# A change to a kernel

A Trainium2 kernel in Tile for eight cores. Each change is traced through the code before it is run; then its result is given, and at the end why.

## The inputs

From the reference program:

~~~python
D_MODEL = 1024
BATCH = 1
SEQ = 256
DEPTH = 2
CHUNK = 64
MIX_WIDTH = D_MODEL
RWKV_HEADS = 8
RWKV_HEAD_DIM = 64
RWKV_WIDTH = RWKV_HEADS * RWKV_HEAD_DIM
DECAY_LORA = 64
ICL_LORA = 64
GATE_LORA = 128
RWKV_IN = 3 * RWKV_WIDTH + DECAY_LORA + ICL_LORA + GATE_LORA
RET_HEADS = 4
RET_QK_DIM = 64
RET_V_DIM = 128
RET_QK_WIDTH = RET_HEADS * RET_QK_DIM
RET_V_WIDTH = RET_HEADS * RET_V_DIM
RET_IN = 2 * RET_QK_WIDTH + 2 * RET_V_WIDTH
PROJ_WIDTH = RWKV_IN + RET_IN
D_FF = 2816
ROPE_BASE = 10000.0
NORM_EPS = 1e-6
LN_X_EPS = 64e-5
kernel_name = "hybrid_rwkv7_retnet_macaron_trunk"
_drawn_inputs = setup_float32
def setup_float32(seed: int = 0) -> dict:
    key = jax.random.key(0)
    ks = jax.random.split(key, 32)
    f32 = jnp.float32
    def nrm(k, shape, scale):
        return jax.random.normal(k, shape, f32) * scale
    decay_speed = -7.0 + 5.0 * jnp.linspace(0.0, 1.0, RWKV_WIDTH, dtype=f32) ** 0.85 + 0.5
    return {
        "x": nrm(ks[0], (BATCH, SEQ, D_MODEL), 1.0),
        "ffn1_norm": 1.0 + nrm(ks[1], (DEPTH, D_MODEL), 0.1),
        "ffn1_w_gate": nrm(ks[2], (DEPTH, D_MODEL, D_FF), D_MODEL ** -0.5),
        "ffn1_w_up": nrm(ks[3], (DEPTH, D_MODEL, D_FF), D_MODEL ** -0.5),
        "ffn1_w_down": nrm(ks[4], (DEPTH, D_FF, D_MODEL), D_FF ** -0.5),
        "mix_norm": 1.0 + nrm(ks[5], (DEPTH, D_MODEL), 0.1),
        "w_in": nrm(ks[6], (DEPTH, D_MODEL, PROJ_WIDTH), D_MODEL ** -0.5),
        "shift_mu": jax.random.uniform(ks[7], (DEPTH, RWKV_IN), f32),
        "w0": decay_speed[None, :] + nrm(ks[8], (DEPTH, RWKV_WIDTH), 0.1),
        "w_lora_up": nrm(ks[9], (DEPTH, DECAY_LORA, RWKV_WIDTH), 0.1),
        "a0": nrm(ks[10], (DEPTH, RWKV_WIDTH), 0.1),
        "a_lora_up": nrm(ks[11], (DEPTH, ICL_LORA, RWKV_WIDTH), 0.5 * ICL_LORA ** -0.5),
        "g_lora_up": nrm(ks[12], (DEPTH, GATE_LORA, RWKV_WIDTH), GATE_LORA ** -0.5),
        "k_k": 0.85 + nrm(ks[13], (DEPTH, RWKV_WIDTH), 0.05),
        "k_a": 1.0 + nrm(ks[14], (DEPTH, RWKV_WIDTH), 0.05),
        "r_k": nrm(ks[15], (DEPTH, RWKV_HEADS, RWKV_HEAD_DIM), 0.1),
        "ln_x_w": 1.0 + nrm(ks[16], (DEPTH, RWKV_WIDTH), 0.1),
        "ln_x_b": nrm(ks[17], (DEPTH, RWKV_WIDTH), 0.01),
        "w_out": nrm(ks[18], (DEPTH, MIX_WIDTH, D_MODEL), MIX_WIDTH ** -0.5),
        "ffn2_norm": 1.0 + nrm(ks[19], (DEPTH, D_MODEL), 0.1),
        "ffn2_w_gate": nrm(ks[20], (DEPTH, D_MODEL, D_FF), D_MODEL ** -0.5),
        "ffn2_w_up": nrm(ks[21], (DEPTH, D_MODEL, D_FF), D_MODEL ** -0.5),
        "ffn2_w_down": nrm(ks[22], (DEPTH, D_FF, D_MODEL), D_FF ** -0.5),
        "final_norm": 1.0 + nrm(ks[23], (D_MODEL,), 0.1),
    }
def setup_float32(seed=0):
    import zlib
    import numpy as np
    out = dict(_drawn_inputs(seed))
    spreads = {}
    factors = {'k_k': 3.041, 'ln_x_b': 8.0}
    for name, (base, spread) in spreads.items():
        noise = np.random.default_rng([zlib.crc32(name.encode()), seed]).standard_normal(out[name].shape)
        drawn = base * np.exp(spread * noise) if base else spread * noise
        out[name] = __import__('jax').numpy.asarray(drawn.astype(out[name].dtype))
    for name, factor in factors.items():
        out[name] = (out[name] * factor).astype(out[name].dtype)
    return out
def setup_inputs():
    return {k: jnp.asarray(v).astype(jnp.bfloat16) for k, v in setup_float32(0).items()}
~~~

## The kernel

This version passes the check below. Parts that the changes do not touch are left out, as marked.

~~~python
import math
import numpy as np
import ml_dtypes
import concourse.bass as bass
from concourse import mybir
BF = mybir.dt.bfloat16
F32 = mybir.dt.float32
A = mybir.AluOpType
AF = mybir.ActivationFunctionType
G = [list(range(8))]
AX = ("core_a", "core_b", "hbm")
CDEC = 0.5 * math.exp(-0.5)
def input_shard_spec():
    v = (None, AX)
    return {
        "ffn1_w_gate": (None, None, AX), "ffn1_w_up": (None, None, AX), "ffn1_w_down": (None, None, AX),
        "ffn2_w_gate": (None, None, AX), "ffn2_w_up": (None, None, AX), "ffn2_w_down": (None, None, AX),
        "w_out": (None, None, AX), "mix_norm": v, "ffn2_norm": v, "final_norm": (AX,),
        "w0": v, "a0": v, "k_k": v, "k_a": v, "ln_x_w": v, "ln_x_b": v, "r_k": (None, AX, None),
        "w_lora_up": (None, None, AX), "a_lora_up": (None, None, AX), "g_lora_up": (None, None, AX),
    }
def _consts():
# ... lines 23 to 26 left out
    eye = np.eye(128)
# ... lines 28 to 65 left out
    dec = np.zeros((4, 128, 384))
# ... lines 67 to 76 left out
    dec = dec.astype(np.float32).astype(ml_dtypes.bfloat16)
    return big, off, dec
def kernel(tc, ins, outs):
    nc = tc.nc
    with (
        tc.sbuf_pool(name="sb", bufs=1) as sb,
        tc.sbuf_pool(name="tmp", bufs=1) as tp,
        tc.psum_pool(name="ps", bufs=1) as pp,
        nc.allow_low_precision(reason="bf16 operands, fp32 accumulation"),
        tc.manual_schedule(engines={mybir.EngineType.Activation, mybir.EngineType.PE, mybir.EngineType.DVE,
                                    mybir.EngineType.Pool}),
    ):
        Kern(tc, ins, outs, sb, tp, pp).run()
class Kern:
    def __init__(self, tc, ins, outs, sb, tp, pp):
        self.tc, self.nc, self.ins, self.outs = tc, tc.nc, ins, outs
        self.sb, self.tp, self.pp = sb, tp, pp
    def ps(self, name):
        return self.pp.tile([128, 512], F32, name=name, tag="ps", bufs=4)
    def pl(self, name):
        return self.pp.tile([128, 512], F32, name=name, tag="lw", bufs=4)
    def mm(self, out, lhsT, rhs, start=True, stop=True):
        return self.nc.tensor.matmul(out, lhsT=lhsT, rhs=rhs, start=start, stop=stop, skip_group_check=True)
    def act(self, out, in_, f, **kw):
        return self.nc.scalar.activation(out, in_, f, **kw)
    def tt(self, out, a, b, op=A.mult):
        return self.nc.vector.tensor_tensor(out, a, b, op=op)
    def ts(self, out, a, s1, s2=None, op0=A.mult, op1=None):
        if op1 is None:
            return self.nc.vector.tensor_scalar(out, a, s1, None, op0=op0)
        return self.nc.vector.tensor_scalar(out, a, s1, s2, op0=op0, op1=op1)
    def stt(self, out, a, s, b, op0, op1):
        return self.nc.vector.scalar_tensor_tensor(out, a, s, b, op0=op0, op1=op1)
    def run(self):
        nc, sb, ins = self.nc, self.sb, self.ins
        sy, ac, gp = nc.sync, nc.scalar, nc.gpsimd
        big, self.off, dec = _consts()
        cdram = nc.inline_tensor(big, name="cbig")
        ddram = nc.inline_tensor(dec, name="cdec")
        nc.scalar.preload_act_table_set("silu_and_others")
        xin = sb.tile([128, 2, 1024], BF, name="xin", tag="io")
        for h in range(2):
            sy.dma_start(out=xin[:, h, :], in_=ins["x"][0][h * 128:(h + 1) * 128, :])
        self.cst = sb.tile([128, big.shape[1]], BF, name="cst")
        ac.dma_start(out=self.cst[:, 0:128], in_=cdram[:, 0:128])
        g1r = sb.tile([8, 128], BF, name="g1r")
        ac.dma_start(out=g1r[:], in_=ins["ffn1_norm"][0].rearrange("(k p) -> k p", p=128))
        self.lq = []
        wgu0 = self.load_gu(0, 1, step=2)
        self.ld(8, False)
        pid = sy.snap(sy.partition_id())
        self.pid = pid
        xo = sb.tile([128, 2, 128], BF, name="xo")
# ... lines 130 to 135 left out
        pr_ = sb.tile([24, 64], BF, name="prows")
        rows = [ins["w0"][:, :], ins["a0"][:, :], ins["k_k"][:, :], ins["k_a"][:, :], ins["r_k"][:, 0, :],
                ins["ln_x_w"][:, :], ins["ln_x_b"][:, :]]
        sm = []
        gr = sb.tile([7, 128], BF, name="gr")
        sm.append((gr[0:2, :], ins["mix_norm"][:, :]))
        sm.append((gr[2:4, :], ins["ffn2_norm"][:, :]))
        sm.append((gr[4:5, :], ins["ffn1_norm"][1][bass.ds(pid * 128, 128)].unsqueeze(0)))
        sm.append((gr[5:7, :], mu[:, 1664:1792]))
        for i, s in enumerate(rows):
            sm.append((pr_[2 * i:2 * i + 2, :], s))
        for i in range(2):
            sm.append((pr_[14 + 2 * i:16 + 2 * i, :], mu[:, 1536 + 64 * i:1600 + 64 * i]))
        for i, o in enumerate((512, 0, 1024)):
            sm.append((pr_[18 + 2 * i:20 + 2 * i, :], mu[:, bass.ds(o + pid * 64, 64)]))
        lwr = sb.tile([128, 2, 2, 128], BF, name="lwr")
        gp.memset(lwr[:], 0.0)
        for i, n in enumerate(("w_lora_up", "a_lora_up")):
            for h in range(2):
                pr = slice(h * 64, h * 64 + 64)
                sm.append((lwr[pr, :, i, pr], ins[n][:, :, :].rearrange("l k c -> k l c")))
        self.glu = sb.tile([128, 2, 64], BF, name="glu")
        sm.append((self.glu[:], ins["g_lora_up"][:, :, :].rearrange("l k c -> k l c")))
        self.dec = sb.tile([128, 384], BF, name="dec")
        sm.append((self.dec[:], ddram[bass.ds(pid // 2, 1), :, :].rearrange("o p c -> (o p) c")))
        big_ = [(self.cst[:, 128:], cdram[:, 128:])] + [None] * 9
        n = 0
        for bg in big_:
            for o_, i_ in sm[n:n + 3]:
                sy.dma_start(out=o_, in_=i_)
            n += 3
            if bg:
                sy.dma_start(out=bg[0], in_=bg[1])
            else:
                self.ld(1, False)
        self.fing = sb.tile([128, 128], BF, name="fing")
        self.epsn = sb.tile([128, 1], F32, name="epsn")
        gp.memset(self.epsn[:], 1e-6)
        self.epsx = sb.tile([128, 1], F32, name="epsx")
        gp.memset(self.epsx[:], 64e-5)
        self.lnh = sb.tile([128, 1], F32, name="lnh")
        gp.memset(self.lnh[:], math.log(0.5))
        self.ones = sb.tile([128, 128], F32, name="ones")
        gp.memset(self.ones[:], 1.0)
        self.oneb = sb.tile([8, 128], BF, name="oneb")
        gp.memset(self.oneb[:], 1.0)
        self.xg = [sb.tile([128, 8, 258], BF, name=f"xg{i}") for i in range(3)]
        for t in self.xg:
            gp.memset(t[:, :, 0:2], 0.0)
        self.xg = self.xg + self.xg
        self.ssq = {i: sb.tile([8, 514], BF, name=f"ssq{i}") for i in (1, 4)}
        self.sst = {i: [sb.tile([128, 8, 1], F32, name=f"sst{i}{h}") for h in range(2)] for i in (2, 3, 5)}
        self.mhalf = sb.tile([128, 1], F32, name="mhalf")
        gp.memset(self.mhalf[:], -0.5)
        self.deferred = []
        self.s1 = [sb.tile([1, 514], BF, name=f"s1{i}") for i in range(2)]
        for t in self.s1:
            gp.memset(t[:], 0.0)
        self.hb = [[sb.tile([128, 3, 128], BF, name=f"hb{j}{h}") for h in range(2)] for j in range(2)]
        for j in range(2):
            for h in range(2):
                gp.memset(self.hb[j][h][:, 1, :], 0.0)
        self.hall = [[(sb.tile([128, 8, 256], BF, name=f"hall{i}_{h}a"), sb.tile([128, 8, 128], BF, name=f"hall{i}_{h}b"))
                      for h in range(2)] for i in range(2)]
        self.hall = self.hall + self.hall
        self.mxr = [sb.tile([128, 8, 128], BF, name=f"mxr{i}") for i in range(2)]
        self.mxw = [sb.tile([128, 8, 128], BF, name=f"mxw{i}") for i in range(2)]
        self.fin = [sb.tile([128, 8, 65], F32, name=f"fin{h}") for h in range(2)]
# ... lines 204 to 211 left out
        self.xhi = sb.tile([128, 256], BF, name="xhi")
        self.xlo = sb.tile([128, 256], BF, name="xlo")
        gp.memset(self.xlo[:], 0.0)
        self.RB = sb.tile([128, 257], F32, name="RB")
        self.RQ = sb.tile([128, 256], F32, name="RQ")
        self.RT = sb.tile([128, 129], F32, name="RT")
# ... lines 218 to 242 left out
    def prep(self, gr):
        nc, sb = self.nc, self.sb
        eye = self.c("eye")
        p = self.ps("pprm")
        self.mm(p[:, 0:7], gr[:], eye[0:7, 0:7])
        self.gs = sb.tile([128, 7], F32, name="gs")
        self.ts(self.gs[:], p[:, 0:7], 1.0)
        self.mugd = self.gs[:, 5:7]
        for i in (0, 1, 4):
            self.ts(self.gs[:, i:i + 1], self.gs[:, i:i + 1], 0.5)
    def prep2(self, pr_, lwr):
        nc, sb = self.nc, self.sb
        eye = self.c("eye")
# ... lines 256 to 258 left out
        self.vec = v = sb.tile([128, 12, 2], F32, name="vec")
        self.ts(v[:], p2[:, 0:24].rearrange("p (i l) -> p i l", l=2), 1.0)
        self.vd = sb.tile([128, 6, 2], F32, name="vd")
# ... lines 262 to 266 left out
        self.lw = sb.tile([128, 2, 3, 128], BF, name="lw")
        self.brk = sb.tile([128, 2, 128], BF, name="brk")
        self.cen = sb.tile([128, 2, 2, 128], BF, name="cen2")
# ... lines 270 to 277 left out
    def c(self, k):
        a, b = self.off[k]
        return self.cst[:, a:b]
    def chunk(self, gate, out, in_):
        def go(gated):
            if gated and gate is not None:
                self.nc.gpsimd.memset(gate, 0.0)
            self.nc.sync.dma_start(out=out, in_=in_)
        self.lq.append(go)
    def ld(self, n, gated=True):
        for _ in range(min(n, len(self.lq))):
            self.lq.pop(0)(gated)
    def load_gu(self, l, w, step=4):
        t = self.sb.tile([128, 8 * 704 + 64], BF, name=f"wgu{l}{w}", tag="wgu", bufs=2)
        v = t[:, 0:5632].rearrange("p (k c) -> p k c", k=8)
        self.nc.gpsimd.memset(t[:, 5632:], 0.0)
        for k in range(0, 8, step):
            for i, n in enumerate(("gate", "up")):
                src = self.ins[f"ffn{w}_w_{n}"][l].rearrange("(k p) c -> p k c", p=128)
                o = k * 704 + i * 352
                self.chunk(t[0:1, o:o + 1], v[:, k:k + step, i * 352:(i + 1) * 352], src[:, k:k + step, :])
        return t
    def load_wd(self, l, w):
        t = self.sb.tile([128, 8, 3, 128], BF, name=f"wd{l}{w}", tag="wd", bufs=2)
        src = self.ins[f"ffn{w}_w_down"][l].rearrange("(r j) c -> r j c", r=8)
        for r in (0, 4):
            self.chunk(t[0:1, r, 0, 0:1], t[0:117, r:r + 4].rearrange("p r b c -> p r (b c)"),
                       src[r:r + 4, 0:351, :].rearrange("r (p b) c -> p r (b c)", b=3))
        self.chunk(None, t[117:118, :, 0, :], src[:, 351:352, :].rearrange("r o c -> o r c"))
        return t
    def load_win(self, l):
        pid = self.pid
        t = self.sb.tile([128, 8, 768], BF, name=f"win{l}", tag="win", bufs=2)
        src = self.ins["w_in"][l].rearrange("(k p) c -> p k c", p=128)
        hd = pid // 2
        def dm(o, n, s):
            self.chunk(t[0:1, 0, o:o + 1], t[:, :, o:o + n], src[:, :, s])
# ... lines 315 to 323 left out
    def load_wo(self, l):
        w = self.sb.tile([128, 8, 128], BF, name=f"wow{l}", tag="wow", bufs=2)
        r = self.sb.tile([128, 8, 128], BF, name=f"wor{l}", tag="wor", bufs=2)
        src = self.ins["w_out"][l]
        for h in range(2):
            pr = slice(h * 64, h * 64 + 64)
            self.chunk(w[h * 64:h * 64 + 1, 0, 0:1], w[pr], src[0:512, :].rearrange("(r q) d -> q r d", q=64))
            self.chunk(r[h * 64:h * 64 + 1, 0, 0:1], r[pr], src[512:1024, :].rearrange("(r q) d -> q r d", q=64))
        return w, r
    def bcast(self, dst, src, pat):
        cc = self.cc
        sem = cc.sems[self.nsem]
        self.nsem += 1
        inc = cc.remote_dma_broadcast_einops(dst, src, remote_sem=sem, repeat=pat)
        cc.wait_inc(sem, inc, acquire=[dst])
    def startup(self, xin, xo, g1r):
        nc, sb = self.nc, self.sb
        ident = self.c("eye")
        g1f = sb.tile([128, 8], F32, name="g1f")
        wm = sb.tile([128, 256], BF, name="warm")
        nc.vector.memset(wm[:], 0.0)
        pw = self.ps("pwarm")
        for _ in range(16):
            self.mm(pw[:, 0:256], wm[:, 0:128], wm[:])
        self.wm = wm
# ... lines 349 to 351 left out
        junk = sb.tile([128, 1024], BF, name="junk")
        ssqt = sb.tile([128, 2], F32, name="ssqt")
        xg = self.xg[0]
        for h in range(2):
            for j in range(2):
                p = self.pp.tile([128, 512], BF, name="pst", tag="ps", bufs=4)
# ... lines 358 to 371 left out
        for h in range(2):
            m = sb.tile([128, 1], F32, name=f"mean0{h}")
# ... lines 374 to 376 left out
    def own_x(self):
        p = self.pp.tile([128, 256], BF, name="pst", tag="ps", bufs=4)
        for h in range(2):
            self.nc.tensor.transpose(p[:, h * 128:(h + 1) * 128], self.xo[:, h, :], self.c("eye"))
        self.ts(self.xhi[:], p[:], 1.0)
    def norm_R(self, h, m):
        r = self.tp.tile([128, 1], F32, name=f"rst{h}")
        self.nc.gpsimd.tensor_tensor(r[:], m, self.mhalf[:], op=A.pow)
        d = self.tp.tile([128, 128], F32, name=f"dgr{h}")
        self.ts(d[:], self.c("eye"), r[:])
        p = self.ps("psR")
        self.mm(p[:, 0:128], self.ones[:, :], d[:])
        self.act(self.RB[:, 1 + h * 128:129 + h * 128], p[:, 0:128], AF.Copy)
    def sum_m(self, xi, h):
        m = self.tp.tile([128, 1], F32, name=f"msum{h}")
        self.nc.vector.reduce_sum(m[:], self.sst[xi][h][:], axis=mybir.AxisListType.XY)
        return m[:]
    def send_x(self, hs, ps, s, gi, xo):
# ... lines 395 to 397 left out
        for h, p in zip(hs, ps):
            xs = tp.tile([128, 128], BF, name=f"xs{h}")
            self.ts(xs[:], p, self.gs[:, gi:gi + 1])
            self.bcast(self.xg[xo][:, :, 2 + h * 128:130 + h * 128], xs[:], "R p c -> S p R c")
        for h, p in zip(hs, ps):
            sq = tp.tile([128, 128], BF, name=f"sq{h}")
            self.act(sq[:], p, AF.Square, scale=s)
            sqs.append(sq)
        def rest():
            for h, p, sq in zip(hs, ps, sqs):
                q = self.ps("psq")
                if to_ffn:
                    self.mm(q[:, 0:1], sq[:], self.c("onec"))
                    sm = tp.tile([128, 1], F32, name=f"smt{h}")
# ... lines 412 to 426 left out
    def run_deferred(self):
        d, self.deferred = self.deferred, []
        for fn in d:
            fn()
    def ffn(self, fi, wgu, wd, xi, xo, gi, first=False, last=False, prep=None, loads=0):
        nc, tp = self.nc, self.tp
        xg = self.xg[xi]
        MB = (118, 117, 117)
        w = lambda k, b, t: wgu[:, k * 704 + t * 352 + b:k * 704 + t * 352 + b + 382:3]
        def gu(p, b, h, t, k):
            self.mm(p[:, 0:128], w(k, b, t), xg[:, k, 2 + h * 128:130 + h * 128], start=(k == 0), stop=(k == 7))
        R = lambda M, h: self.RB[:M, 1 + h * 128:129 + h * 128]
        def ev1(p, b, h):
            M = MB[b]
            t1 = tp.tile([128, 128], BF, name="t1", bufs=3)
            self.tt(t1[:M], p[:M, 0:128], R(M, h))
            sl = tp.tile([128, 128], BF, name="sil", bufs=3)
            self.act(sl[:M], t1[:M], AF.Silu)
            return sl
        def ev2(p, sl, b, h):
            M = MB[b]
            rs = tp.tile([128, 128], F32, name="rs", bufs=2)
            self.tt(rs[:M], sl[:M], R(M, h))
            hb = self.hb[fi % 2][h]
            self.tt(hb[:M, b, :], p[:M, 0:128], rs[:M])
            if b == 1:
                self.bcast(self.hall[fi][h][0][:118], hb[:118, 0:2, :].rearrange("p b c -> p (b c)"), "R p c -> S p R c")
            elif b == 2:
                self.bcast(self.hall[fi][h][1][:117], hb[:117, 2, :], "R p c -> S p R c")
        PG, PU = [None] * 3, [None] * 3
# ... lines 457 to 483 left out
        GB, UB, SB = [None] * 3, [None] * 3, [None] * 3
        def gB(b):
            GB[b] = self.ps(f"pg{b}")
            for k in range(8):
                gu(GB[b], b, 1, 0, k)
        def uB(b):
            UB[b] = self.pl(f"pu{b}")
            for k in range(8):
                gu(UB[b], b, 1, 1, k)
        gB(0)
        if not first:
            self.norm_R(1, self.sum_m(xi, 1))
        gB(1)
# ... lines 497 to 506 left out
        if prep:
            self.own_x()
            prep()
        if not (fi == 1):
            nc.scalar.preload_act_table_set("natural_log_exp_and_others")
        if last:
            return self.final(fi, wd)
        for h in range(2):
            pd = self.ps(f"pd{h}")
            sl = slice(h * 128, h * 128 + 128)
            if not first:
                self.mm(pd[:, 0:128], self.c("eye2"), self.xhi[:, sl], start=True, stop=False)
                self.mm(pd[:, 0:128], self.c("eye2"), self.xlo[:, sl], start=False, stop=False)
            for b in range(3):
                M = MB[b]
                for r in range(8):
                    self.mm(pd[:, 0:128], wd[:M, r, b, :], self.hsl(fi, h, b, M, r),
                            start=(first and b == 0 and r == 0), stop=(b == 2 and r == 7))
                if h == 1 and b == 0:
                    pend()
                if first and b == 1:
                    self.mm(pd[:, 0:128], self.c("eye2"), self.xhi[:, sl], start=False, stop=False)
            rest = self.send_x([h], [pd[:, 0:128]], 0.5, gi, xo)
            if h == 0:
                pend = rest
            else:
                self.deferred.append(rest)
    def hsl(self, fi, h, b, M, r):
        a, c = self.hall[fi][h]
        return c[:M, r, :] if b == 2 else a[:M, r, b * 128:b * 128 + 128]
    def final(self, fi, wd):
        nc, tp, sb = self.nc, self.tp, self.sb
        for h in range(2):
            pd = self.pl(f"pd{h}")
            payf = sb.tile([128, 65], F32, name=f"pay{h}")
            pay = payf[:].bitcast(BF)
# ... lines 543 to 545 left out
            for b in range(3):
                M = 118 if b == 0 else 117
                for r in range(8):
                    self.mm(pd[:, 0:128], self.hsl(fi, h, b, M, r), wd[:M, r, b, :], start=False,
                            stop=(b == 2 and r == 7))
            self.tt(pay[:, 0:128], pd[:, 0:128], self.fing[:])
            jk = tp.tile([128, 128], BF, name="jk")
            self.act(jk[:], pd[:, 0:128], AF.Square, scale=0.5, accum_out=payf[:, 64:65])
            self.bcast(self.fin[h][:], payf[:], "R p c -> S p R c")
        o = sb.tile([128, 2, 8, 128], BF, name="o", tag="io")
        for h in range(2):
            fv = self.fin[h][:].bitcast(BF)
            st = sb.tile([128, 1], F32, name=f"st{h}")
            nc.vector.reduce_sum(st[:], self.fin[h][:, :, 64:65], axis=mybir.AxisListType.XY)
            l2 = sb.tile([128, 1], F32, name=f"l2{h}")
            self.act(l2[:], st[:], AF.Ln, scale=1.0 / 1024, bias=self.epsn[:])
            rr = sb.tile([128, 1], F32, name=f"rr{h}")
            self.act(rr[:], l2[:], AF.Exp, scale=-0.5, bias=self.lnh[:])
            self.ts(o[:, h, 0:5, :], fv[:, 0:5, 0:128], rr[:])
            self.act(o[:, h, 5:8, :], fv[:, 5:8, 0:128], AF.Copy, scale=rr[:])
            nc.sync.dma_start(out=self.outs[0][0][h * 128:(h + 1) * 128, :],
                              in_=o[:, h].rearrange("p r c -> p (r c)"))
    def fill(self, n):
        while self.fq and n > 0:
            c, fn = self.fq.pop(0)
            fn()
            n -= c
    def mixer(self, l, win, wo, xi, xo, gi):
        nc, tp = self.nc, self.tp
        gp = nc.gpsimd
        xg = self.xg[xi]
        V = lambda i: self.vec[:, i, l:l + 1]
        VD = lambda i: self.vd[:, i, l:l + 1]
        wow, wor = wo
        f = lambda n, sh, dt=BF: tp.tile(sh, dt, name=n)
        HP = [slice(0, 64), slice(64, 128)]
        v2 = lambda t: t[:].rearrange("p (c t) -> p c t", c=2)
        eye64, lev, mg = self.c("eye64"), self.c("lev"), self.c("maskg")
        def proj(p, col, ks):
            for k in ks:
                for h in range(2):
                    self.mm(p[HP[h], 0:129], win[:, k, col:col + 64], xg[:, k, 1 + 128 * h:130 + 128 * h],
                            start=(k == 0), stop=(k == 7))
        def mulR(name, p):
            a = f("sa_" + name, [128, 129])
            self.tt(a[:], p[:, 0:129], self.RT[:])
            return a
        def shift(name, a, mu, eng=None):
            d = f("sd_" + name, [128, 128])
            (eng or nc.vector).tensor_tensor(d[:], a[:, 0:128], a[:, 1:129], op=A.subtract)
            s = f("ss_" + name, [128, 128])
            self.stt(s[:], d[:], mu, a[:, 1:129], A.mult, A.add)
            return s
        gau = f("gau", [128, 257])
        qku = f("qku", [128, 256])
        rv = f("rv", [128, 256])
        pgd = self.ps("pgdA")
        for k in range(8):
            self.mm(pgd[:, 0:129], win[:, k, 128:256], xg[:, k, 1:130], start=(k == 0), stop=(k == 7))
        self.run_deferred()
        self.ld(11 if l == 0 else 4)
        self.act(gau[:, 0:129], pgd[:, 0:129], AF.Copy)
        def retA():
            pqk = self.ps("pqkA")
            for k in range(8):
                self.mm(pqk[:, 0:128], win[:, k, 448:576], xg[:, k, 2:130], start=(k == 0), stop=(k == 7))
            prv = self.ps("prvA")
            for k in range(8):
                self.mm(prv[:, 0:128], xg[:, k, 2:130], win[:, k, 576:704], start=(k == 0), stop=(k == 7))
            self.act(qku[:, 0:128], pqk[:, 0:128], AF.Copy)
            self.act(rv[:, 0:128], prv[:, 0:128], AF.Copy)
        if l == 1:
            retA()
        if self.p2:
            self.p2()
# ... lines 621 to 624 left out
        for j, o in enumerate((0, 257)):
            for h in range(2):
                self.mm(pR[HP[h], 0:129], self.oneb[:, 0:64], q[:, o + 128 * h:o + 129 + 128 * h],
                        start=(j == 0), stop=(j == 1))
        proj(p_wd, 0, range(3, 8))
# ... lines 630 to 634 left out
        proj(p_k, 320, range(8))
        a_wd = mulR("wd", p_wd)
        s_wd = shift("wd", a_wd, V(7))
        tw = f("tw", [128, 128])
        self.act(tw[:], s_wd[:], AF.Tanh)
        for pq_ in HP:
            gp.tensor_copy(self.RB[pq_, 0:129], self.RT[0:64, :])
            gp.tensor_copy(self.RB[pq_, 129:257], self.RT[64:128, 1:129])
        p_ad = self.pl("p_ad")
        proj(p_ad, 64, range(8))
        p_r = self.pl("p_r")
        proj(p_r, 256, range(8))
        pz = self.ps("pz")
        self.mm(pz[:, 0:128], self.lw[:, l, 0, :], tw[:])
        if l == 0:
            retA()
        self.ret_fill(l, win, xg, gau, qku, rv, V, mulR, proj)
        T = self.T
        self.fill(8)
        a_k = mulR("k", p_k)
        s_k = shift("k", a_k, V(9))
        th = f("th", [128, 128], F32)
        self.act(th[:], pz[:, 0:128], AF.Tanh, scale=0.5, bias=VD(0))
        kk = f("kk", [128, 128])
        self.ts(kk[:], s_k[:], V(2))
        a_ad = mulR("ad", p_ad)
        ei = f("ei", [128, 2, 65])
        ksq = f("ksq", [128, 129])
        gp.memset(ei[:, :, 0:1], 1.0)
        gp.memset(ksq[:, 0:1], 0.0)
        gp.tensor_copy(self.RQ[0:64, :], self.RB[0:64, 1:257])
        gp.tensor_tensor(self.RQ[64:128, :], self.RB[64:128, 1:257], self.RB[64:128, 1:257], op=A.mult)
        if l == 0:
            self.ld(4)
        cs = f("cs", [128, 128], F32)
        for c in range(2):
            sl = slice(c * 64, c * 64 + 64)
            nc.vector.tensor_tensor_scan(cs[:, sl], th[:, sl], self.ones[:, 0:64], 0.0, op0=A.add, op1=A.add)
        a_r = mulR("r", p_r)
        d_r = f("sd_r", [128, 128])
        gp.tensor_tensor(d_r[:], a_r[:, 0:128], a_r[:, 1:129], op=A.subtract)
        pa = self.ps("pa")
        self.mm(pa[:, 0:128], self.lw[:, l, 1, :], a_ad[:, 1:129], start=True, stop=False)
        self.mm(pa[:, 0:128], self.lw[:, l, 2, :], a_ad[:, 0:128], start=False, stop=True)
        self.tt(ksq[:, 1:129], kk[:], kk[:])
        self.fill(8)
        pq = self.ps("pq")
        self.mm(pq[:, 0:2], ksq[:, 1:129], self.c("bmc"))
        self.mm(pq[:, 2:4], ksq[:, 0:128], self.c("bmc"))
        en = f("en", [128, 2, 64])
        dcy = f("dcy", [128, 2], F32)
        csv = cs[:].rearrange("p (c t) -> p c t", c=2)
        ta = f("ta", [128, 128])
        self.act(ta[:], pa[:, 0:128], AF.Tanh, scale=0.5, bias=VD(1))
        self.act(ei[:, :, 1:65], csv, AF.Exp, scale=-CDEC)
        self.act(en[:], csv, AF.Exp, scale=CDEC)
        km = f("km", [128, 128])
        self.act(km[:], ta[:], AF.Identity, scale=VD(2), bias=VD(3))
        self.act(dcy[:], csv[:, :, 63], AF.Exp, scale=-CDEC)
        KR = f("KR", [128, 2, 2, 64])
        BK = f("BK", [128, 2, 2, 64])
        b2 = f("b2", [128, 128])
        self.stt(b2[:], ta[:], 1.0, kk[:], A.add, A.mult)
        self.tt(KR[:, 0], v2(kk), ei[:, :, 0:64])
        self.tt(BK[:, 0], v2(b2), en[:])
        lam = f("lam", [128, 4], F32)
        self.ts(lam[:], pq[:, 0:4], -2e-24, op0=A.min)
        nc.vector.reciprocal(lam[:], lam[:])
        self.fill(8)
        PG = [self.ps(f"pgram{h}") for h in range(2)]
        CP = HP
        for h in range(2):
            for c in range(2):
                self.mm(PG[h][CP[c], 0:64], BK[HP[h], 0, c, :], KR[HP[h], 0, c, :])
                self.mm(PG[h][CP[c], 256:320], KR[HP[h], 0, c, :], BK[HP[h], 0, c, :])
        fl = lambda t, i: t[:, i].rearrange("p c t -> p (c t)")
        ptm = self.ps("ptm")
        self.mm(ptm[:, 0:128], fl(BK, 0), self.c("eye"))
        self.mm(ptm[:, 256:384], fl(KR, 0), self.c("eye"))
        ZW = [[None] * 6 for _ in range(2)]
        for h in range(2):
            zw = f(f"ZW{h}0", [128, 128])
            self.stt(zw[:, 0:64], PG[h][:, 256:320], lam[:, 2 + h:3 + h], lev[:, 0:64], A.mult, A.mult)
            self.stt(zw[:, 64:128], PG[h][:, 0:64], lam[:, h:h + 1], mg[:, 0:64], A.mult, A.mult)
            ZW[h][0] = zw
        Zc = lambda h, i, c: ZW[h][i][CP[c], 0:64]
        Wc = lambda h, i, c: ZW[h][i][CP[c], 64:128]
        PTW = [self.pl(f"ptw{h}") for h in range(2)]
        def initT(h):
            for c in range(2):
                self.mm(PTW[h][CP[c], 0:64], Wc(h, 0, c), eye64[CP[c]], start=True, stop=False)
                self.mm(PTW[h][CP[c], 64:128], eye64[CP[c]], Wc(h, 0, c), start=False, stop=False)
        def hopT(i, h):
            n = 128 if i < 4 else 64
            for c in range(2):
                self.mm(PTW[h][CP[c], 0:64], Wc(h, i, c), Zc(h, i, c), start=False, stop=True)
            if i < 4:
                for c in range(2):
                    self.mm(PTW[h][CP[c], 64:128], Zc(h, i, c), Wc(h, i, c), start=False, stop=True)
            zw = f(f"ZW{h}{i + 1}", [128, 128])
            self.tt(zw[:, 0:n], PTW[h][:, 0:n], lev[:, 64 + i * 128:64 + i * 128 + n])
            ZW[h][i + 1] = zw
        PY = [None, None]
        Y = [f(f"Y{h}", [128, 128]) for h in range(2)]
        def hopY(i, h):
            for c in range(2):
                self.mm(PY[h][CP[c], 0:128], Zc(h, i, c), Y[h][CP[c], :], start=False, stop=True)
            Yn = f(f"Y{h}", [128, 128])
            self.act(Yn[:], PY[h][:, 0:128], AF.Copy)
            Y[h] = Yn
        for h in range(2):
            self.act(Y[h][:, 0:64], ptm[:, h * 64:h * 64 + 64], AF.Copy, scale=lam[:, h:h + 1])
        for h in range(2):
            initT(h)
            hopT(0, h)
        s_r = f("ss_r", [128, 128])
        self.stt(s_r[:], d_r[:], V(10), a_r[:, 1:129], A.mult, A.add)
        self.tt(KR[:, 1], v2(s_r), ei[:, :, 1:65])
        kh = f("kh", [128, 128])
        self.tt(kh[:], s_k[:], km[:])
        self.tt(BK[:, 1], v2(kh), en[:])
        T["kh"], T["s_r"] = kh, s_r
        for h in range(2):
            for c in range(2):
                self.mm(PG[h][CP[c], 64:128], BK[HP[h], 0, c, :], KR[HP[h], 1, c, :])
                self.mm(PG[h][CP[c], 128:256], BK[HP[h], 1, c, :], KR[HP[h], :, c, :])
        self.mm(ptm[:, 128:256], fl(BK, 1), self.c("eye"))
        for h in range(2):
            self.stt(Y[h][:, 64:128], PG[h][:, 64:128], lam[:, h:h + 1], mg[:, 64:128], A.mult, A.mult)
        tm = f("tm", [128, 3, 128])
        self.act(tm[:, 0:2], ptm[:, 128:384].rearrange("p (i c) -> p i c", i=2), AF.Copy)
        if l == 0:
            self.ld(3)
        else:
            self.ld(5)
        for h in range(2):
            hopT(1, h)
        GK = [f(f"GK{h}", [128, 128]) for h in range(2)]
        for h in range(2):
            self.tt(GK[h][:], PG[h][:, 128:256], mg[:, 128:256])
        def hopY0(h):
            PY[h] = self.pl(f"pY{h}")
            for c in range(2):
                self.mm(PY[h][CP[c], 0:128], eye64[CP[c]], Y[h][CP[c], :], start=True, stop=False)
            hopY(0, h)
        for h in range(2):
            hopY0(h)
        self.fill(4)
        for h in range(2):
            hopT(2, h)
        for h in range(2):
            hopY(1, h)
        self.fill(4)
        for h in range(2):
            hopT(3, h)
        for h in range(2):
            hopY(2, h)
        self.fill(5)
        for h in range(2):
            hopT(4, h)
# ... lines 795 to 797 left out
        ptv = self.ps("ptv")
        self.mm(ptv[:, 0:128], a_v[:, 1:129], self.cen[:, l, 0, :], start=True, stop=False)
        self.mm(ptv[:, 0:128], a_v[:, 0:128], self.cen[:, l, 1, :], start=False, stop=True)
        self.ts(tm[:, 2], ptv[:, 0:128], 1.0)
        self.fill(4)
        for h in range(2):
            hopY(4, h)
        ktok = lambda c, h: tm[CP[c], 0, HP[h]]
        Ktok = lambda c, h: tm[CP[c], 1, HP[h]]
        Vtok = lambda c, h: tm[CP[c], 2, HP[h]]
        pav = self.ps("pav")
        for h in range(2):
            for c in range(2):
                self.mm(pav[CP[c], h * 64:h * 64 + 64], GK[h][CP[c], 0:64], Vtok(c, h))
        av = f("av", [128, 2, 64])
        self.ts(av[:], pav[:, 0:128].rearrange("p (h c) -> p h c", h=2), 1.0)
        AV = lambda c, h: av[CP[c], h, :]
# ... lines 815 to 818 left out
        Q = lambda c, h: Y[h][CP[c], 0:64]
        E = lambda c, h: Y[h][CP[c], 64:128]
        OY = [None, None]
        def initOY(c):
            p = self.pl(f"pOY{c}")
            for h in range(2):
                o = HP[h]
                fin = (c == 0 and h == 0)
                self.mm(p[o, 0:64], AV(c, h), E(c, h), start=True, stop=False)
                self.mm(p[o, 0:64], Vtok(c, h), GK[h][CP[c], 64:128], start=False, stop=fin)
            OY[c] = p
# ... lines 830 to 833 left out
        PS = [p01, p01, p2]
# ... lines 835 to 839 left out
        MF = [None, None]
# ... lines 841 to 850 left out
        S = [f(f"S{ch}", [128, 64]) for ch in range(3)]
        def stS(ch):
            o = HP[hn[ch]]
            self.ts(S[ch][o, :], PS[ch][o, 0:64], decs[ch])
        def stM(ch):
            o = HP[hn[ch]]
            nx = ch + 1
            self.mm(PS[nx][HP[hn[nx]], 0:64], Ms[nx % 2][o, :], S[ch][o, :], start=False, stop=True)
        def stO(ch):
            o = HP[hn[ch]]
            self.mm(OY[(ch + 1) % 2][o, 0:64], S[ch][o, :], Fs[(ch + 1) % 2][o, :], start=False, stop=True)
        def addM(c):
            Ms[c] = f(f"Ms{c}", [128, 64])
            self.tt(Ms[c][:], MF[c][:, 0:64], eye64, A.add)
        def addF(c):
            Fs[c] = f(f"Fs{c}", [128, 64])
            self.tt(Fs[c][:], MF[c][:, 64:128], KR[:, 1, c, :], A.add)
        stS(0)
        addM(1)
# ... lines 870 to 872 left out
        stO(0)
        stS(1)
        stM(1)
        addF(0)
        stO(1)
        stS(2)
        stO(2)
        self.fill(100)
        pms, u0, g1, g2 = self.rout
        nc.scalar.preload_act_table_set("natural_log_exp_and_others")
        ysq = f("ysq", [128, 128])
        ug = f("ug", [128, 128], F32)
        lm = f("lm", [128, 128], F32)
        pv = self.ps("pv")
# ... lines 887 to 897 left out
        for c in range(2):
            sl = slice(c * 64, c * 64 + 64)
            self.tt(ug[:, sl], OY[c][:, 0:64], g1[:, sl])
        mr = f("mr", [128, 128])
        self.tt(mr[:], u0[:], rm[:])
        self.bcast(self.mxr[l][:], mr[:], "R p c -> S p R c")
        un = f("un", [128, 128], F32)
# ... lines 905 to 909 left out
        for _ in range(30):
            self.mm(pw[:, 0:128], self.wm[:, 0:128], self.wm[:, 0:128])
        pds = [self.pl("pd0"), self.pl("pd1")]
        for h in range(2):
            sl = slice(h * 128, h * 128 + 128)
            self.mm(pds[h][:, 0:128], self.c("eye"), self.xhi[:, sl], start=True, stop=False)
            self.mm(pds[h][:, 0:128], self.c("eye"), self.xlo[:, sl], start=False, stop=False)
        for src, w in ((self.mxr[l], wor), (self.mxw[l], wow)):
            for r in range(8):
                for h in range(2):
                    self.mm(pds[h][:, 0:128], w[HP[h], r, :], src[HP[h], r, :], start=False,
                            stop=(src is self.mxw[l] and r == 7))
        nc.scalar.preload_act_table_set("silu_and_others")
        self.deferred.append(self.send_x([0, 1], [p[:, 0:128] for p in pds], 1.0, gi, xo))
    def ret_fill(self, l, win, xg, gau, qku, rv, V, mulR, proj):
        nc, tp, gp = self.nc, self.tp, self.nc.gpsimd
        f = lambda n, sh, dt=BF: tp.tile(sh, dt, name=n)
        self.T = T = {}
        q = self.fq
        P = lambda fn: q.append((1, fn))
        add = lambda fn: q.append((0, fn))
        def new(k, t):
            T[k] = t
            return t
        def mmk(key, sl, lw, rhs, mids={}):
            def one(k):
                if k == 0:
                    new(key, self.ps(key))
                self.mm(T[key][sl], lw(k), rhs(k), start=(k == 0), stop=(k == 7))
            for k in range(8):
                if k in mids:
                    mids[k]()
                P(lambda k=k: one(k))
        hh = (slice(0, 128), slice(0, 128))
        mmk("pqkB", hh, lambda k: win[:, k, 448:576], lambda k: xg[:, k, 130:258])
        def m1():
            add(lambda: self.act(qku[:, 128:256], T["pqkB"][:, 0:128], AF.Copy))
            add(lambda: gp.tensor_tensor(new("qk", f("qk", [128, 256]))[:], qku[:], self.RQ[:], op=A.mult))
            add(lambda: gp.tensor_tensor(new("r1", f("r1", [128, 256]))[:], T["qk"][:], self.c("cos"), op=A.mult))
        mmk("pgdB", hh, lambda k: win[:, k, 128:256], lambda k: xg[:, k, 130:258], {4: m1})
        def m2():
            add(lambda: self.act(gau[:, 129:257], T["pgdB"][:, 0:128], AF.Copy))
            add(lambda: gp.tensor_tensor(new("ga", f("ga", [128, 257]))[:], gau[:], self.RB[:, 0:257], op=A.mult))
            add(lambda: gp.tensor_tensor(new("gd_", f("gd_", [128, 256]))[:], T["ga"][:, 0:256], T["ga"][:, 1:257], op=A.subtract))
        mmk("prvB", hh, lambda k: xg[:, k, 130:258], lambda k: win[:, k, 576:704], {4: m2})
        def vone(k):
            if k == 0:
                new("p_v", self.ps("p_v"))
            proj(T["p_v"], 384, [k])
        for k in range(8):
            if k == 2:
                add(lambda: self.act(rv[:, 128:256], T["prvB"][:, 0:128], AF.Copy))
            P(lambda k=k: vone(k))
        P(lambda: self.mm(new("prt", self.ps("prt"))[:, 0:256], self.c("perm"), T["qk"][:]))
        add(lambda: new("a_v", mulR("v", T["p_v"])))
        add(lambda: self.stt(new("gsf", f("gsf", [128, 256]))[:], T["gd_"][:], self.mugd[:, l:l + 1], T["ga"][:, 1:257], A.mult, A.add))
        add(lambda: gp.tensor_tensor(new("rkp", f("rkp", [128, 128]))[:], T["s_r"][:], T["kh"][:], op=A.mult))
        def m3():
            add(lambda: self.act(new("tg", f("tg", [128, 256]))[:], T["gsf"][:], AF.Tanh, scale=0.5))
            add(lambda: self.tt(new("r2", f("r2", [128, 256]))[:], T["prt"][:, 0:256], self.c("sin")))
            add(lambda: gp.tensor_tensor(new("sdv", f("sdv", [128, 128]))[:], T["a_v"][:, 0:128], T["a_v"][:, 1:129], op=A.subtract))
        def m4():
            add(lambda: self.tt(new("qr", f("qr", [64, 256]))[:], T["r1"][0:64, :], T["r2"][0:64, :], A.add))
            add(lambda: self.tt(new("kr", f("kr", [64, 256]))[:], T["r1"][64:128, :], T["r2"][64:128, :], A.add))
        mmk("prg", (slice(0, 64), slice(0, 256)), lambda k: win[:, k, 704:768], lambda k: xg[:, k, 2:258], {1: m3, 4: m4})
        def sc1():
            p = new("psc", self.ps("psc"))
            self.mm(p[:, 0:256], T["kr"][:, 0:128], T["qr"][:])
        P(sc1)
        P(lambda: self.mm(T["psc"][:, 256:384], T["kr"][:, 128:256], T["qr"][:, 128:256]))
        add(lambda: self.act(new("rgu", f("rgu", [64, 256]))[:], T["prg"][0:64, 0:256], AF.Copy))
        add(lambda: gp.tensor_tensor(new("rgp", f("rgp", [64, 256]))[:], T["rgu"][:], self.RB[0:64, 1:257], op=A.mult))
        add(lambda: self.ts(new("sg", f("sg", [128, 256]))[:], T["tg"][:], 0.5, 0.5, op0=A.mult, op1=A.add))
        P(lambda: self.mm(new("pb", self.ps("pb"))[:, 0:128], self.brk[:, l, :], T["rkp"][:]))
        add(lambda: self.tt(new("sc", f("sc", [128, 384]))[:], T["psc"][:, 0:384], self.dec[:]))
        def gate():
            p = new("pgg", self.ps("pgg"))
            for h in range(2):
                self.mm(p[h * 64:h * 64 + 64, 0:128], self.glu[:, l, :], T["sg"][:, h * 128:h * 128 + 128])
# ... lines 989 to 992 left out
        def outp():
            p = new("po", self.ps("po"))
            self.mm(p[:, 0:256], rv[:, 0:128], T["sc"][:, 0:256], start=True, stop=False)
            self.mm(p[:, 128:256], rv[:, 128:256], T["sc"][:, 256:384], start=False, stop=True)
# ... lines 997 to 1001 left out
        def ms():
            p = new("pms", self.ps("pms"))
            for h in range(2):
                self.mm(p[h * 64:h * 64 + 64, 0:128], self.c("m128"), T["osq"][:, h * 128:h * 128 + 128])
        P(ms)
        def gated():
            u0 = new("u0", f("u0", [128, 128]))
            for h in range(2):
                sl = slice(h * 128, h * 128 + 128)
                self.tt(u0[h * 64:h * 64 + 64, :], T["po"][0:64, sl], T["sgl"][:, sl])
        add(gated)
        add(lambda: self.stt(new("g2", f("g2", [128, 128]))[:], T["bv"][:], V(6), T["gg"][:], A.add, A.mult))
        def done():
            self.rout = (T["pms"], T["u0"], T["g1"], T["g2"])
        add(done)
~~~

## The check

Each version is built for the chip and then run in the instruction-level simulator with its race detector on. The run must end, and the outputs must be finite and agree with the reference within bounds. A version can fail by a data race, a semaphore race, a deadlock, NaN or inf, wrong values, a read of memory that it has not written, or a refusal by the build. The simulator fills memory that was never written with NaN and refuses most reads of bytes that still belong to an earlier tile. Tile gives a tile its slot at its first write; tiles of one tag take their slots in the order in which the code first writes them, while other ready work may be reordered; a deadlock over slots is found when the kernel is built.

## Change 1, to the kernel above

~~~diff
--- before.py
+++ after.py
@@ -157,18 +157,20 @@
         self.glu = sb.tile([128, 2, 64], BF, name="glu")
         sm.append((self.glu[:], ins["g_lora_up"][:, :, :].rearrange("l k c -> k l c")))
         self.dec = sb.tile([128, 384], BF, name="dec")
-        sm.append((self.dec[:], ddram[bass.ds(pid // 2, 1), :, :].rearrange("o p c -> (o p) c")))
-        big_ = [(self.cst[:, 128:], cdram[:, 128:])] + [None] * 9
+        big_ = [(self.cst[:, 128:], cdram[:, 128:])] + [None] * 4
         n = 0
         for bg in big_:
-            for o_, i_ in sm[n:n + 3]:
+            for o_, i_ in sm[n:n + 5]:
                 sy.dma_start(out=o_, in_=i_)
-            n += 3
+            n += 5
             if bg:
                 sy.dma_start(out=bg[0], in_=bg[1])
             else:
                 self.ld(1, False)
+        assert n >= len(sm)
         self.fing = sb.tile([128, 128], BF, name="fing")
+        self.chunk(self.dec[0:1, 0:1], self.dec[:], ddram[bass.ds(pid // 2, 1), :, :].rearrange("o p c -> (o p) c"))
+        self.lq = self.lq[:6] + self.lq[-1:] + self.lq[6:-1]
         self.epsn = sb.tile([128, 1], F32, name="epsn")
         gp.memset(self.epsn[:], 1e-6)
         self.epsx = sb.tile([128, 1], F32, name="epsx")
@@ -514,6 +516,8 @@
         for h in range(2):
             pd = self.ps(f"pd{h}")
             sl = slice(h * 128, h * 128 + 128)
+            if first and h == 1:
+                self.warm(20, pd)
             if not first:
                 self.mm(pd[:, 0:128], self.c("eye2"), self.xhi[:, sl], start=True, stop=False)
                 self.mm(pd[:, 0:128], self.c("eye2"), self.xlo[:, sl], start=False, stop=False)
@@ -570,6 +574,10 @@
             c, fn = self.fq.pop(0)
             fn()
             n -= c
+    def warm(self, n, p=None):
+        p = p if p is not None else self.wb
+        for _ in range(n):
+            self.mm(p[:, 384:512], self.wm[:, 0:128], self.wm[:, 0:128], start=False, stop=True)
     def mixer(self, l, win, wo, xi, xo, gi):
         nc, tp = self.nc, self.tp
         gp = nc.gpsimd
@@ -603,7 +611,7 @@
         for k in range(8):
             self.mm(pgd[:, 0:129], win[:, k, 128:256], xg[:, k, 1:130], start=(k == 0), stop=(k == 7))
         self.run_deferred()
-        self.ld(11 if l == 0 else 4)
+        self.ld(18 if l == 0 else 4)
         self.act(gau[:, 0:129], pgd[:, 0:129], AF.Copy)
         def retA():
             pqk = self.ps("pqkA")
@@ -646,22 +654,25 @@
         proj(p_r, 256, range(8))
         pz = self.ps("pz")
         self.mm(pz[:, 0:128], self.lw[:, l, 0, :], tw[:])
-        if l == 0:
-            retA()
+        self.wb = None
         self.ret_fill(l, win, xg, gau, qku, rv, V, mulR, proj)
         T = self.T
         self.fill(8)
         a_k = mulR("k", p_k)
-        s_k = shift("k", a_k, V(9))
+        d_k = f("sd_k", [128, 128])
+        self.tt(d_k[:], a_k[:, 0:128], a_k[:, 1:129], A.subtract)
+        a_ad = mulR("ad", p_ad)
+        s_k = f("ss_k", [128, 128])
+        self.stt(s_k[:], d_k[:], V(9), a_k[:, 1:129], A.mult, A.add)
         th = f("th", [128, 128], F32)
         self.act(th[:], pz[:, 0:128], AF.Tanh, scale=0.5, bias=VD(0))
         kk = f("kk", [128, 128])
         self.ts(kk[:], s_k[:], V(2))
-        a_ad = mulR("ad", p_ad)
         ei = f("ei", [128, 2, 65])
         ksq = f("ksq", [128, 129])
         gp.memset(ei[:, :, 0:1], 1.0)
         gp.memset(ksq[:, 0:1], 0.0)
+        gp.tensor_tensor(ksq[:, 1:129], kk[:], kk[:], op=A.mult)
         gp.tensor_copy(self.RQ[0:64, :], self.RB[0:64, 1:257])
         gp.tensor_tensor(self.RQ[64:128, :], self.RB[64:128, 1:257], self.RB[64:128, 1:257], op=A.mult)
         if l == 0:
@@ -676,8 +687,7 @@
         pa = self.ps("pa")
         self.mm(pa[:, 0:128], self.lw[:, l, 1, :], a_ad[:, 1:129], start=True, stop=False)
         self.mm(pa[:, 0:128], self.lw[:, l, 2, :], a_ad[:, 0:128], start=False, stop=True)
-        self.tt(ksq[:, 1:129], kk[:], kk[:])
-        self.fill(8)
+        self.fill(16 if l == 0 else 8)
         pq = self.ps("pq")
         self.mm(pq[:, 0:2], ksq[:, 1:129], self.c("bmc"))
         self.mm(pq[:, 2:4], ksq[:, 0:128], self.c("bmc"))
@@ -694,13 +704,15 @@
         KR = f("KR", [128, 2, 2, 64])
         BK = f("BK", [128, 2, 2, 64])
         b2 = f("b2", [128, 128])
+        lam = f("lam", [128, 4], F32)
+        self.ts(lam[:], pq[:, 0:4], -2e-24, op0=A.min)
+        nc.vector.reciprocal(lam[:], lam[:])
         self.stt(b2[:], ta[:], 1.0, kk[:], A.add, A.mult)
         self.tt(KR[:, 0], v2(kk), ei[:, :, 0:64])
         self.tt(BK[:, 0], v2(b2), en[:])
-        lam = f("lam", [128, 4], F32)
-        self.ts(lam[:], pq[:, 0:4], -2e-24, op0=A.min)
-        nc.vector.reciprocal(lam[:], lam[:])
         self.fill(8)
+        if l == 0:
+            self.fill(8)
         PG = [self.ps(f"pgram{h}") for h in range(2)]
         CP = HP
         for h in range(2):
@@ -744,34 +756,29 @@
             Y[h] = Yn
         for h in range(2):
             self.act(Y[h][:, 0:64], ptm[:, h * 64:h * 64 + 64], AF.Copy, scale=lam[:, h:h + 1])
-        for h in range(2):
-            initT(h)
-            hopT(0, h)
         s_r = f("ss_r", [128, 128])
         self.stt(s_r[:], d_r[:], V(10), a_r[:, 1:129], A.mult, A.add)
         self.tt(KR[:, 1], v2(s_r), ei[:, :, 1:65])
+        self.fill(4)
+        for h in range(2):
+            initT(h)
+            hopT(0, h)
+        self.fill(3)
+        for h in range(2):
+            for c in range(2):
+                self.mm(PG[h][CP[c], 64:128], BK[HP[h], 0, c, :], KR[HP[h], 1, c, :])
+        for h in range(2):
+            self.stt(Y[h][:, 64:128], PG[h][:, 64:128], lam[:, h:h + 1], mg[:, 64:128], A.mult, A.mult)
         kh = f("kh", [128, 128])
         self.tt(kh[:], s_k[:], km[:])
-        self.tt(BK[:, 1], v2(kh), en[:])
         T["kh"], T["s_r"] = kh, s_r
-        for h in range(2):
-            for c in range(2):
-                self.mm(PG[h][CP[c], 64:128], BK[HP[h], 0, c, :], KR[HP[h], 1, c, :])
-                self.mm(PG[h][CP[c], 128:256], BK[HP[h], 1, c, :], KR[HP[h], :, c, :])
-        self.mm(ptm[:, 128:256], fl(BK, 1), self.c("eye"))
-        for h in range(2):
-            self.stt(Y[h][:, 64:128], PG[h][:, 64:128], lam[:, h:h + 1], mg[:, 64:128], A.mult, A.mult)
-        tm = f("tm", [128, 3, 128])
-        self.act(tm[:, 0:2], ptm[:, 128:384].rearrange("p (i c) -> p i c", i=2), AF.Copy)
         if l == 0:
             self.ld(3)
         else:
             self.ld(5)
         for h in range(2):
             hopT(1, h)
-        GK = [f(f"GK{h}", [128, 128]) for h in range(2)]
-        for h in range(2):
-            self.tt(GK[h][:], PG[h][:, 128:256], mg[:, 128:256])
+        self.tt(BK[:, 1], v2(kh), en[:])
         def hopY0(h):
             PY[h] = self.pl(f"pY{h}")
             for c in range(2):
@@ -779,12 +786,20 @@
             hopY(0, h)
         for h in range(2):
             hopY0(h)
-        self.fill(4)
         for h in range(2):
             hopT(2, h)
         for h in range(2):
+            for c in range(2):
+                self.mm(PG[h][CP[c], 128:256], BK[HP[h], 1, c, :], KR[HP[h], :, c, :])
+        self.mm(ptm[:, 128:256], fl(BK, 1), self.c("eye"))
+        GK = [f(f"GK{h}", [128, 128]) for h in range(2)]
+        for h in range(2):
+            self.tt(GK[h][:], PG[h][:, 128:256], mg[:, 128:256])
+        tm = f("tm", [128, 3, 128])
+        self.act(tm[:, 0:2], ptm[:, 128:384].rearrange("p (i c) -> p i c", i=2), AF.Copy)
+        for h in range(2):
             hopY(1, h)
-        self.fill(4)
+        self.fill(8 if l == 0 else 4)
         for h in range(2):
             hopT(3, h)
         for h in range(2):
@@ -876,7 +891,9 @@
         addF(0)
         stO(1)
         stS(2)
+        self.warm(6, T["po"])
         stO(2)
+        self.warm(4, T["po"])
         self.fill(100)
         pms, u0, g1, g2 = self.rout
         nc.scalar.preload_act_table_set("natural_log_exp_and_others")
@@ -935,13 +952,19 @@
             def one(k):
                 if k == 0:
                     new(key, self.ps(key))
+                self.wb = T[key]
                 self.mm(T[key][sl], lw(k), rhs(k), start=(k == 0), stop=(k == 7))
             for k in range(8):
                 if k in mids:
                     mids[k]()
                 P(lambda k=k: one(k))
         hh = (slice(0, 128), slice(0, 128))
-        mmk("pqkB", hh, lambda k: win[:, k, 448:576], lambda k: xg[:, k, 130:258])
+        if l == 0:
+            mmk("pqkA", hh, lambda k: win[:, k, 448:576], lambda k: xg[:, k, 2:130])
+            mmk("prvA", hh, lambda k: xg[:, k, 2:130], lambda k: win[:, k, 576:704],
+                {4: lambda: add(lambda: self.act(qku[:, 0:128], T["pqkA"][:, 0:128], AF.Copy))})
+        mmk("pqkB", hh, lambda k: win[:, k, 448:576], lambda k: xg[:, k, 130:258],
+            {4: lambda: add(lambda: self.act(rv[:, 0:128], T["prvA"][:, 0:128], AF.Copy))} if l == 0 else {})
         def m1():
             add(lambda: self.act(qku[:, 128:256], T["pqkB"][:, 0:128], AF.Copy))
             add(lambda: gp.tensor_tensor(new("qk", f("qk", [128, 256]))[:], qku[:], self.RQ[:], op=A.mult))
@@ -955,6 +978,7 @@
         def vone(k):
             if k == 0:
                 new("p_v", self.ps("p_v"))
+            self.wb = T["p_v"]
             proj(T["p_v"], 384, [k])
         for k in range(8):
             if k == 2:
~~~

### Trace

1. Hunks in order.
- `run`: `dec` leaves `sm`. The loop goes from 10 trips of 3 to 5 trips of 5, with 4 `ld(1, False)` instead of 9. `dec` becomes a gated chunk placed at index 6 of `lq`.
- `ffn`: `self.warm(20, pd)` on `pd1` of the first ffn.
- New `warm`: zero matmuls into columns 384:512 with `start=False`.
- `mixer`: `ld(11)` becomes `ld(18)` for l=0. `retA` for l=0 moves into the queue. `a_ad` comes earlier, and `ksq` is squared on Pool. Fill counts change, and `lam` comes earlier.
- Chunk section: `s_r`, `KR[:,1]`, `initT`, the `PG` columns, `BK[:,1]`, `GK` and `tm` are reordered.
- Tail: `warm` on `T["po"]`, 6 and 4 matmuls.
- `ret_fill`: `self.wb` is set, and `pqkA` and `prvA` are queued for l=0.

2. Small loads. `sm` now holds gr 4, `rows` 7, the mu loop 2, the next loop 3, lwr 4, glu 1: 21. Five trips of 5 cover 25, so `assert n >= len(sm)` holds and every small tile is still loaded.

3. Chunk queue. The initial `ld(8, False)` empties the eight chunks of `wgu0`. The loop then pops 4 instead of 9, so 5 chunks move later, and `dec` adds one: a shift of 6. `self.lq[:6] + self.lq[-1:] + self.lq[6:-1]` keeps each element once, and the last is `dec`, because `self.chunk(...)` stands on the line above. `ld(18)` pops 7 more than before, so the queue after it is one chunk shorter.
Could a delayed chunk be a `win0` piece read by `pgd` before `ld(18)`? The `load_wd` chunks number 3; those of `load_win`, the calls that build `lq`, and the `ld` calls reached through `loads` are in left-out lines of `load_win`, `run` and `ffn`. The printed lines neither show a missing piece nor exclude one. Index 6 agrees with a tail of about six first-layer pieces going before `dec`.

4. `dec` gating. The memset covers `self.dec[0:1, 0:1]` on Pool, and the DMA writes all of `dec`, ordered by Tile as overlapping writes. The reader is `sc`, emitted far after `ld(18)`. Could one extra gated memset block Pool on a slot? At the start of the first mixer the first ffn's matmuls on `wgu01` and `wd01` are already issued, so the second slot of each tag, and then the first, can be had without later mixer work. No printed line makes that memset wait on the mixer.

5. `warm(20, pd)` on `pd1`. The operands are `self.wm`, zeroed by `nc.vector.memset(wm[:], 0.0)`, and 384:512 is inside the 512 fp32 columns. It is the first write of a fresh tile with `start=False`. The PSUM page of the Trainium skill says such a matmul adds where the bit is set and overwrites where it is clear, and that a `first_mm` clears the whole bank. The visible `ps` tenants before it open with `start=True` and write at most columns 0:256, so bits at 384:512 are clear and zeros are stored. The real group then opens with `start=(first and b == 0 and r == 0)`, which clears the bits again. Only `pd[:, 0:128]` is read, so even a stale value in 384:512 could not reach an output.

6. `warm` on `po`. `outp` opens with `start=True` at 0:256 and then 128:256, so bits at 384:512 are clear and the data columns are untouched. `gated` reads columns 0:256. PE writing beside an ACT or DVE reader of that bank is ordered by Tile's bank-level dependencies.

7. Fill units, l=0: pqkA 1-8, prvA 9-16, pqkB 17-24, pgdB 25-32, prvB 33-40, p_v 41-48, prt 49, prg 50-57, psc 58-59, pb 60, gate 61, outp 62, then ms. The fills take 8 | 9-24 | 25-32 | 33-40 | 41-44 | 45-47 | 48-55 | 56-60 | `sc`, 61 and on. `po` therefore exists before `warm` if the left-out part adds no more than one unit; the fill of 4 has room.
l=1 starts with pqkB: 8, 16, 24, 28, 31, 35, 40, 44. Unit 44 is pb, so gate and outp must come from fills in left-out mixer lines for `T["po"]` to be present. Lines 815-818 and 830-850 are unseen. This is open, with no printed failure.

8. Names used by the queue. `rkp` needs `T["s_r"]` and `T["kh"]`: both are set before `hopT(1)`, while units up to 47 (l=0) or 31 (l=1) stop inside p_v. `a_v` is queued after prt, reached in the fill after `hopY(1)`, and used by `ptv` later. `qk` reads all of `qku`: the `pqkA` copy is queued in the middle of prvA, before m1. The `rv` first half is copied in the middle of pqkB, before `outp`. `RQ` is written on Pool before the fill that holds m1, in both layers.

9. Slots of tag `ps` (4), l=0 order: pz, pqkA, pa, prvA, pqkB, pq, pgdB, prvB, PG0, PG1, ptm, p_v, prt, prg. Distance-four pairs:
- pz to pqkB: `th` is read earlier.
- pqkA to pq: copied before unit 13.
- pa to pgdB: `ta` comes first.
- prvA to prvB: copied by unit 21.
- pqkB to PG0: copied before unit 29.
- pq to PG1: `lam` comes first.
- pgdB to ptm: copied before unit 37.

10. prvB to p_v needs care. PG0, PG1 and ptm now stay live until `GK` and `tm`, so p_v must take prvB's slot, yet prvB's copy is emitted at `if k == 2`, after two p_v units. Is that a cycle? PE waits at p_v k=0 for the ACT copy. That copy needs only prvB's finished matmuls and the preceding ACT work, the last being `Y[h][:, 0:64]` from ptm and `lam`; the matmuls behind these are all issued on PE before p_v. ACT advances, prvB is released and PE resumes: no cycle. Units 41-47 allocate no other `ps` tile, and prt comes after `GK` and `tm` are emitted. In l=1 p_v is units 25-32 with the same boundary, since 31 is reached before `GK`.

11. Late slots. `po` is held to the second `warm`. `pms` is held through `self.rout` already. The printed tag `lw` tiles `OY` take two of four. The two tiles of `PS` and the two of `MF` have unseen tags. Eight live tiles (OY 2, PS 2, MF 2, po, pms) fit eight slots if split 4 and 4, with `pav` freed by `av`. Nothing printed exceeds that.

12. Reordered chunk math.
- `Y[:, 64:128]` gets its stt after the `PG` 64:128 matmuls and before `hopY0`.
- Those matmuls read `KR[:,1]`, written just above.
- `PG` 128:256 and ptm 128:256 follow `BK[:,1]`, and `GK` and `tm` follow them.
- The later `start=True` matmuls clear bits only; `PG` and ptm columns already stored keep their data, and each piece there is a single matmul.
- `hopT(1)` and `hopT(2)` need only `ZW`.

13. Pool square: `gp.tensor_tensor(ksq[:, 1:129], kk[:], kk[:])` has SBUF operands, legal for Pool. `kk` is written on DVE above, and column 0 keeps its memset. `d_k`, `s_k` and `a_ad` keep the same values; `lam` reads pq after both of its matmuls.

14. Weighing. No printed line yields a fault. The riskiest new access is p_v taking prvB's slot while PG and ptm are live; it is closed by the ACT copy's independence of p_v. Residual risk sits in unseen `ld` counts and in the l=1 presence of `T["po"]`. The forecast is a pass.

Verdict before the run: it passes the check (chance of passing: 66 in 100).

### Result

The version passed the check.

## Why change 1 passed

A near version deadlocked:

~~~text
concourse.bass_interp.DeadlockException: Deadlock detected!
Tile ptm_867 (needed by I-868, InstMatmult from kernel.py::99) is waiting for a slot of tag 'ps' of pool 'ps' (bufs=4); all of that tag's slots are held by pgdB_838, pgram0_857, pgram1_858, prvB_852.
Tile wd12_1848 (needed by I-2152, InstDMACopy from kernel.py::287) is waiting for a slot of tag 'wd' of pool 'sb' (bufs=2); all of that tag's slots are held by wd02_571, wd11_574.
If the tiles on a line above must be live at the same time, raise bufs= for their tag or give some of them another tag.
[cut]
~~~

From that version to this one:

~~~diff
--- before.py
+++ after.py
@@ -688,5 +688,5 @@
         self.mm(pa[:, 0:128], self.lw[:, l, 1, :], a_ad[:, 1:129], start=True, stop=False)
         self.mm(pa[:, 0:128], self.lw[:, l, 2, :], a_ad[:, 0:128], start=False, stop=True)
-        self.fill(12 if l == 0 else 8)
+        self.fill(16 if l == 0 else 8)
         pq = self.ps("pq")
         self.mm(pq[:, 0:2], ksq[:, 1:129], self.c("bmc"))
~~~

The tightest place is slot reuse of tag `ps` (bufs=4) at `ptm` in layer 0. Counted from `pgdB`, the tag's next first writes are `prvB`, `pgram0`, `pgram1` and `ptm`; the first three still hold their slots when `ptm` is first written, so with 4 slots `ptm` needs `pgdB` to be released. The reader that frees `pgdB` is the `gau[:, 129:257]` copy on ACT, queued by `m2` just ahead of unit 37.

With `self.fill(16 if l == 0 else 8)` the fills before `ptm` are 8, 16, 8 and 8, which is 40 units. The copy is therefore emitted before `ptm`. `prvB` is complete too, so its own copy, emitted after two `p_v` units, waits on nothing that stands behind `p_v`.

The near version's 12 gives 36 units, and `fill` stops exactly before `m2`'s entries. PE then waits at `ptm` for `pgdB`. The copy of `pgdB` is emitted later on ACT, behind `self.act(Y[h][:, 0:64], ptm[...])`, which needs `ptm`. ACT keeps written order under `manual_schedule`, so this is a cycle. The message names the same four holders: `pgdB`, `pgram0`, `pgram1`, `prvB`. Its `wd12` line is likely a consequence of the stall.

The slot rule comes from the stated check and the message; the order comes from the code.

On a chip. No chip run of this version is shown, and a pass in the simulator leaves that open.

The trace in hindsight. Step 9 decided it: "pgdB to ptm: copied before unit 37" is the margin that the near version lost, since 8+12+8+8 = 36 stops one unit short and 8+16+8+8 = 40 does not. Step 10 rightly closed the next reuse, `prvB` to `p_v`, through ACT order; step 9 did not spell out the ACT half of the `ptm` cycle. Steps 3, 7 and 11 rested partly on left-out lines: the `ld` counts, the presence of `T["po"]` in layer 1, and the unseen tags of `PS` and `MF`. The result settles these for the simulator: the build found `po` and no slot cycle, and the values agreed.

To carry over. When queued filler work shares PSUM slots with the main chain, recount which units each `fill` emits and check that the copy freeing a slot stands ahead of any work on the copying engine that needs the tile that reuses it, and waits on nothing that PE issues behind that tile's first write.
